# A change to a kernel

A Trainium2 kernel in raw Bass. Each change is traced through the code before it is run; then its result is given, and at the end why.

## The inputs

From the reference program:

~~~python
D_MODEL = 2048
BATCH = 1
SEQ = 256
DEPTH = 2
N_HEADS = 16
HEAD_DIM = D_MODEL // N_HEADS
BRANCH = N_HEADS * HEAD_DIM
PLE_DIM = 256
ROPE_THETA = 10000.0
SB_Q_BLOCK = 128
MOBA_BLOCK = 256
MOBA_TOPK = 3
MOBA_Q_CHUNK = 64
N_A = DEPTH // 2
N_B = DEPTH - N_A
DEEPNORM_ALPHA = (2.0 * DEPTH) ** 0.25
DEEPNORM_BETA = (8.0 * DEPTH) ** -0.25
LN_EPS = 1e-5
NEG_BIG = -1e30
kernel_name = 'yoco_stickbreak_moba_hybrid'
_drawn_inputs = setup_inputs
def setup_inputs(seed: int = 0) -> dict:
    key = jax.random.key(seed)
    ks = jax.random.split(key, 13)
    f32 = jnp.float32
    def nrm(k, shape, scale):
        return jax.random.normal(k, shape, f32) * scale
    return {
        'x': nrm(ks[0], (BATCH, SEQ, D_MODEL), 1.0),
        'p': nrm(ks[1], (DEPTH, BATCH, SEQ, PLE_DIM), 1.0),
        'w_in_a': nrm(ks[2], (N_A, D_MODEL, 4 * BRANCH), D_MODEL ** -0.5),
        'w_out_a': nrm(ks[3], (N_A, BRANCH, D_MODEL), BRANCH ** -0.5 * DEEPNORM_BETA),
        'w_kv': nrm(ks[4], (D_MODEL, 2 * BRANCH), D_MODEL ** -0.5),
        'ln_kv_g': 1.0 + nrm(ks[5], (D_MODEL,), 0.02),
        'ln_kv_b': nrm(ks[6], (D_MODEL,), 0.02),
        'w_in_b': nrm(ks[7], (N_B, D_MODEL, 2 * BRANCH), D_MODEL ** -0.5),
        'w_out_b': nrm(ks[8], (N_B, BRANCH, D_MODEL), BRANCH ** -0.5 * DEEPNORM_BETA),
        'ln_g': 1.0 + nrm(ks[9], (DEPTH, D_MODEL), 0.02),
        'ln_b': nrm(ks[10], (DEPTH, D_MODEL), 0.02),
        'w_ple': nrm(ks[11], (DEPTH, PLE_DIM, D_MODEL), PLE_DIM ** -0.5),
        'w_ple_gate': nrm(ks[12], (DEPTH, D_MODEL, D_MODEL), D_MODEL ** -0.5),
    }
def setup_inputs(seed=0):
    import zlib
    import numpy as np
    out = dict(_drawn_inputs(seed))
    spreads = {}
    factors = {'ln_kv_g': 8.0, 'ln_kv_b': 8.0}
    for name, (base, spread) in spreads.items():
        noise = np.random.default_rng([zlib.crc32(name.encode()), seed]).standard_normal(out[name].shape)
        drawn = base * np.exp(spread * noise) if base else spread * noise
        out[name] = jnp.asarray(drawn.astype(out[name].dtype))
    for name, factor in factors.items():
        out[name] = (out[name] * factor).astype(out[name].dtype)
    return out
~~~

## The kernel

This version passes the check below. Parts that the changes do not touch are left out, as marked.

~~~python
import math
from contextlib import ExitStack
import concourse.bass as bass
import numpy as np
from concourse import mybir
F32 = mybir.dt.float32
F32R = mybir.dt.float32r
BF16 = mybir.dt.bfloat16
ALU = mybir.AluOpType
ACT = mybir.ActivationFunctionType
AX = mybir.AxisListType
P = 128
NEG = -1e30
LN_EPS = 1e-5
COLS = 512
PIECE_K = 2
# ... lines 17 to 22 stand in the diff
    TT = T // P
    KT = D // P
    DH = P
    HG = COLS // DH
    G = D // COLS
    PC = KT // PIECE_K
    HALF = DH // 2
    LAYERS = w_ple.shape[0]
    ALPHA = (2.0 * LAYERS) ** 0.25
    SCALE = 1.0 / math.sqrt(DH)
    SC = 3 * P
    assert TT == 2 and PC == SPLITS and LAYERS == 2 and HG == 4 and G == 4
    N_QKVZ = 0
    N_OUT = [N_QKVZ + 4 * G * PC, 0]
# ... lines 37 to 41 left out
    N_OUT[1] = N_KV + 2 * G * PC
# ... lines 43 to 46 left out
    C_QKVZ = 0
    C_OUT = [C_QKVZ + 4 * G, 0]
# ... lines 49 to 52 left out
    C_OUT[1] = C_KV + 2 * G
    C_GATE[1] = C_OUT[1] + G
    S_X = 0
    S_OUT = [PC, PC + 4 * G]
# ... lines 57 to 63 left out
    with ExitStack() as ctx:
        def sb(name, shape, dt=F32):
            return ctx.enter_context(nc.sbuf_tensor(name, [P, *shape], dt))
        def sem(name):
            return ctx.enter_context(nc.semaphore(name))
# ... lines 69 to 71 left out
        act0 = sb("act0", [2, KT, T], F32R)
        act1 = sb("act1", [2, KT, T], F32R)
        big0 = sb("big0", [TT * D])
        big1_at = nc.sbuf_base
        big1 = sb("big1", [TT * D])
        q_parts = nc.alloc_sbuf_tensor_at("q_parts", [P, 2, HG, T], F32R, offset=big1_at)
        k_parts = nc.alloc_sbuf_tensor_at("k_parts", [P, 2, HG, P], F32R, offset=big1_at + 4 * 2 * HG * T)
        sp_parts = nc.alloc_sbuf_tensor_at("sp_parts", [P, 2, 2, 2, SC], F32R, offset=big1_at)
        w_parts = nc.alloc_sbuf_tensor_at("w_parts", [P, 2, 2, 2, T], F32R, offset=big1_at)
        heads = sb("heads", [3 * HG * T + 2 * 2 * SC])
# ... lines 82 to 88 left out
        ident = sb("ident", [P])
# ... lines 90 to 98 left out
        var_eps = sb("var_eps", [TT])
        minus_half = sb("minus_half", [TT])
        rstd = sb("rstd", [TT])
        shift = sb("shift", [TT])
        neg_max = sb("neg_max", [2, 2 * TT])
        row_sum = sb("row_sum", [2, 2 * TT])
        acc = ctx.enter_context(nc.psum_tensor("acc", [P, 4 * COLS], F32))
# ... lines 106 to 113 stand in the diff
        res = [big1[:, :].rearrange(tokens, t=TT), big0[:, :].rearrange(tokens, t=TT)]
        ple = [big0[:, :].rearrange(tokens, t=TT), big1[:, :].rearrange(tokens, t=TT)]
        HT = HG * T
        kT = heads[:, 0:HT].rearrange("p (h t) -> p h t", t=T)
        qT = heads[:, HT:2 * HT].rearrange("p (h t) -> p h t", t=T)
        prob = heads[:, 2 * HT:2 * HT + 4 * SC].rearrange("p (b h c) -> p b h c", b=2, c=SC)
# ... lines 120 to 125 stand in the diff
        stage_kt = stage[:, :].rearrange("p (k t) -> p k t", t=T)
        stage_tn = stage[:, :].rearrange(tokens, t=TT)
        p_raw = stage[:, 0:PIECE_K * T].rearrange("p (k t) -> p k t", t=T)
        neg_upper_raw, neg_ones_raw = stage[:, 0:P], stage[:, P:2 * P]
        k1_parts = act1[:, :, KT - HG:KT, :]
        w1_parts = k1_parts.rearrange("p s (b h) t -> p s b h t", b=2)
        p_act = act0[:, :, KT - PIECE_K:KT, :]
        p_last = act1[:, :, 0:PIECE_K, :]
        LAST_PARTS = ((0, 0, COLS), (1, 0, COLS // 2), (1, COLS // 2, COLS))
        aux_b = aux[:, :].rearrange("p (b n) -> p b n", n=COLS)
        aux_kt = [aux[:, 0:HT].rearrange("p (k t) -> p k t", t=T),
                  aux[:, HT:2 * HT].rearrange("p (k t) -> p k t", t=T)]
        def acc_of(parity):
            if isinstance(parity, int):
                return acc[:, parity * 2 * COLS:(parity + 1) * 2 * COLS].rearrange(tokens, t=TT)
            return acc[:, bass.ts(parity, 2 * COLS)].rearrange(tokens, t=TT)
# ... lines 142 to 170 left out
        qT_ready = sem("act_qT_ready")
        kT_ready = sem("act_kT_ready")
# ... lines 173 to 178 left out
        q_hi = sem("act_q_hi")
        k_hi = sem("act_k_hi")
        v_hi = sem("act_v_hi")
        weights_hi = sem("act_weights_hi")
        sz_ready = sem("act_sz_ready")
# ... lines 184 to 189 left out
        chunk_evac = sem("dve_chunk_evac")
# ... lines 191 to 196 left out
        k_lo = sem("dve_k_lo")
        v_lo = sem("dve_v_lo")
        weights_lo = sem("dve_weights_lo")
        gated = sem("dve_gated")
# ... lines 201 to 205 left out
        stats_done = sem("dve_stats_done")
        moments_done = sem("dve_moments_done")
        var_done = sem("dve_var_done")
        shift_done = sem("dve_shift_done")
        normed_0 = sem("dve_normed_0")
# ... lines 211 to 216 stand in the diff
        p_kept = sem("act_p_kept")
        last_product = sem("dve_last_product")
        qT_psum = sem("pe_qT_psum")
        kT_psum = sem("pe_kT_psum")
        scores_ready = sem("pe_scores_ready")
# ... lines 222 to 224 left out
        zT_psum = sem("pe_zT_psum")
# ... lines 226 to 229 left out
        def _(sp):
            def load(n, r, matrix, j, c):
                rows = matrix[j * PIECE_K * P:(j + 1) * PIECE_K * P, :]
                cols = rows[:, c * COLS:(c + 1) * COLS] if isinstance(c, int) else rows[:, bass.ts(c, COLS)]
                if not isinstance(n, int) or n >= RAWS:
# ... lines 235 to 243 stand in the diff
                    rows = slice((j * PIECE_K + i) * P, (j * PIECE_K + i + 1) * P)
                    sp.dma_start(x_raw[:, PIECE_K * j + i], xt[rows, :]).then_inc(x_sem, 16)
                    sp.dma_start(raw[:, j, i], wa[rows, 0:COLS]).then_inc(w_sem, 16)
            for j in range(RAWS, PC):
                sp.dma_start(x_raw[:, PIECE_K * j:PIECE_K * (j + 1), :],
                             xt[j * PIECE_K * P:(j + 1) * PIECE_K * P, :].rearrange("(k p) t -> p k t", p=P)) \
                    .then_inc(x_landed[j], 16)
                load(j, j, wa, j, 0)
# ... lines 252 to 279 stand in the diff
                sp.dma_start(out[:, bass.ts(c, COLS)].rearrange("(t p) n -> p t n", p=P),
                             columns(res[1], c)).then_inc(out_stored, 16)
            for i, (t, lo, hi) in enumerate(LAST_PARTS):
                sp.wait_ge(x2_ready, 2 * G + i)
                sp.dma_start(out[t * P:(t + 1) * P, (G - 1) * COLS + lo:(G - 1) * COLS + hi],
                             columns(res[1], G - 1)[:, t, lo:hi]).then_inc(out_stored, 16)
            sp.wait_ge(out_stored, 16 * (G - 1 + len(LAST_PARTS)))
        @block.gpsimd
        def _(pool):
# ... lines 289 to 317 left out
            pool.wait_ge(piece_used, 1)
# ... lines 319 to 323 left out
            pool.wait_ge(act_ready, S_OUT[0] + G)
# ... lines 325 to 331 left out
            with pool.Fori(0, G) as g:
                pool.wait_ge(qT_ready, g + (G + 1))
                pool.wait_ge(scores_ready, g * 2 + 2 * G)
                nc.gpsimd.tensor_copy(qT[:, :, 0:P], quarter(q_all, g)[:, :, 0:P]).then_inc(q_group_ready, 1)
# ... lines 336 to 341 left out
            pool.wait_ge(act_ready, S_OUT[1] + G)
# ... lines 343 to 345 left out
        def _(act):
            def split(n, r):
                act.wait_ge(w_landed[r % RAWS], n * 4 + (16 - 4 * (r % RAWS)))
                if not isinstance(n, int) or n >= SPLITS:
                    act.wait_ge(piece_used, n - SPLITS + 1)
                nc.scalar.activation(w_hi[:, r], raw[:, r % RAWS], ACT.Copy).then_inc(hi_ready, 1)
            def pieces(n, base, after=None, count=PC, before=None):
                for j in range(count):
                    for step in (before or {}).get(j, ()):
                        step()
                    if not isinstance(n, int) or n + j + SPLITS < PIECES:
                        split(n + (j + SPLITS), (base + j) % SPLITS)
                    for step in (after or {}).get(j, ()):
                        step()
# ... lines 360 to 375 stand in the diff
            def stick_weights_hi(k, b):
                act.wait_ge(w_ready, k * 2 + (b + 1))
# ... lines 378 to 384 stand in the diff
                nc.scalar.activation(q1_parts[:, 0], quarter(q_all, k - G)[:, :, P:T], ACT.Copy).then_inc(q_hi, 1)
            def values_hi_b(k, n_end):
                act.wait_ge(piece_used, n_end)
                act.wait_ge(scores_ready, k * 2 + 2)
                nc.scalar.activation(v1_parts[:, 0], acc_of(1)[:, 0], ACT.Copy).then_inc(v_hi, 1)
            def exp_abs(k, b):
# ... lines 391 to 393 left out
                nc.scalar.activation(prob[:, b], prob[:, b], ACT.Exp, scale=-1.0).then_inc(exp_done, 1)
# ... lines 395 to 397 left out
                    nc.scalar.activation(prob[:, b], prob[:, b], ACT.Ln, bias=1.0).then_inc(ln_done, 1)
            def softplus_hi(k, b):
                act.wait_ge(sp_ready, k * 2 + (b + 1))
                nc.scalar.activation(sp_parts[:, 0, b], prob[:, b], ACT.Copy).then_inc(sp_hi, 1)
            def stick_weights(k, b):
# ... lines 403 to 416 stand in the diff
                    for h in range(2):
                        lo, hi = (0, P) if t == 0 else (P, SC)
                        i = 2 * t + h
                        last = nc.scalar.activation(prob[:, b, h, lo:hi], aux_b[:, 2 * b + h, lo:hi], ACT.Exp,
                                                    bias=neg_max[:, b, i:i + 1],
                                                    accum_out=row_sum[:, b, i:i + 1])
                last.then_inc(probs_raw, 1)
            def probsT_copies(k, b):
                act.wait_ge(probsT_psum, (k - G) * 2 + (b + 1))
                s = scores_of(b)
                nc.scalar.activation(prob[:, b, :, T:SC], s[:, :, T:SC], ACT.Copy).then_inc(w_ready, 1)
                nc.scalar.activation(w1_parts[:, 0, b], s[:, :, 0:T], ACT.Copy).then_inc(weights_hi, 1)
            for j in range(RAWS):
                for i, (x_sem, w_sem, x_done, w_done) in enumerate((
# ... lines 431 to 436 left out
                    nc.scalar.activation(w_hi[:, j, i], raw[:, j, i], ACT.Copy).then_inc(w_done, 1)
            for j in range(RAWS, PC):
                act.wait_ge(x_landed[j], 16)
                part = slice(PIECE_K * j, PIECE_K * (j + 1))
                nc.scalar.activation(act0[:, 0, part], x_raw[:, part], ACT.Copy).then_inc(act_hi, 1)
# ... lines 442 to 444 left out
            nc.scalar.activation(neg_ones[:, :], neg_ones_raw, ACT.Copy).then_inc(masks_done, 1)
            def after_k(k):
                return {4: [lambda: q_copies(k)]}
# ... lines 448 to 455 left out
            def gate_group(k):
                return {2: [lambda: silu_z_group(k)], 3: [lambda: gated_hi(k, k)]}
# ... lines 458 to 467 left out
            def split_p(layer):
                act.wait_ge(p_landed, 16 * (layer + 1))
                act.wait_ge(piece_used, N_OUT[layer])
                nc.scalar.activation(p_act[:, 0], p_raw, ACT.Copy).then_inc(p_hi, 1)
            def ple_out(layer, c):
                act.wait_ge(piece_used, N_PLE[layer] + c + 1)
                src = (aux if c < 2 else acc)[:, (c % 2) * 2 * COLS:(c % 2 + 1) * 2 * COLS]
                nc.scalar.activation(columns(ple[layer], c), src.rearrange(tokens, t=TT), ACT.Copy) \
                    .then_inc(ple_evac, 1)
            def normalise(k, src, dst):
                act.wait_ge(shift_done, k + 1)
                nc.scalar.activation(dst[:, 1], src[:, 1], ACT.Identity, bias=shift[:, 1:2],
                                     scale=rstd[:, 1:2]).then_inc(normed_1, 1)
# ... lines 481 to 483 left out
            def sigmoid_gate(layer, c, parity):
                act.wait_ge(piece_used, c * PC + (N_GATE[layer] + PC))
# ... lines 486 to 489 left out
                nc.scalar.activation(stage_tn, acc_of(parity), ACT.Sigmoid).then_inc(sig_ready, 1)
# ... lines 491 to 493 left out
            def keep_p():
                act.wait_ge(p_ready, LAYERS)
                act.wait_ge(piece_used, N_PLE[1])
                nc.scalar.activation(p_last, p_act.bitcast(F32), ACT.Copy).then_inc(p_kept, 1)
            def out_ple_gate(layer, after_out):
# ... lines 499 to 514 left out
                if layer:
                    pieces(n + (G - 1) * PC, n, count=1)
                    for t in range(TT):
                        act.wait_ge(*((tile_0_done, LAYERS + 1) if t == 0 else (piece_used, N_LAST)))
# ... lines 519 to 551 left out
        def _(dve):
# ... lines 553 to 556 left out
            def pieces(n, base, after=None, count=PC, before=None):
                for j in range(count):
                    for step in (before or {}).get(j, ()):
                        step()
                    if not isinstance(n, int) or n + j + SPLITS < PIECES:
                        split(n + (j + SPLITS), (base + j) % SPLITS)
                    for step in (after or {}).get(j, ()):
                        step()
            def operand_lo(s, dst, src, c):
                dve.wait_ge(act_hi, s + 1)
                nc.vector.tensor_tensor(quarter(dst[:, 1], c), src, quarter(dst[:, 0], c).bitcast(F32),
                                        ALU.subtract).then_inc(act_ready, 1)
# ... lines 569 to 574 stand in the diff
                                               op0=ALU.max, op1=ALU.add).then_inc(sp_raw, 1)
                dve.wait_ge(sp_raw, k * 2 + (b + 1))
                for h in range(2):
                    diagonal = prob[:, b, h].rearrange("p (s c) -> p s c", c=P)[:, 0:3:2]
                    last = nc.vector.tensor_tensor(diagonal, diagonal,
                                                   past[:, :].unsqueeze(1).broadcast_to((P, 2, P)), ALU.mult)
                last.then_inc(sp_ready, 1)
            def mask_scores(k, b, mask):
                blocks = scores_of(b).rearrange("p h (s c) -> p h s c", c=P)[:, :, 0:3:2]
                nc.vector.tensor_tensor(blocks, blocks, mask[:, :].unsqueeze(1).unsqueeze(1).broadcast_to((P, 2, 2, P)),
                                        ALU.add).then_inc(masked, 1)
            def mask_stick(k, b):
                dve.wait_ge(cum_ready, k * 2 + (b + 1))
# ... lines 588 to 600 stand in the diff
                                        ALU.subtract).then_inc(v_lo, 1)
            def stick_weights_lo(k, b):
                dve.wait_ge(weights_hi, k * 2 + (b + 1))
                nc.vector.tensor_tensor(w_parts[:, 1, b], prob[:, b, :, 0:T], w_parts[:, 0, b].bitcast(F32),
                                        ALU.subtract).then_inc(weights_lo, 1)
            def softplus_lo(k, b):
                dve.wait_ge(sp_hi, k * 2 + (b + 1))
                nc.vector.tensor_tensor(sp_parts[:, 1, b], prob[:, b], sp_parts[:, 0, b].bitcast(F32),
                                        ALU.subtract).then_inc(sp_lo, 1)
            def gate_group(k, c, sz):
                dve.wait_ge(sz_ready, k + 1)
                dve.wait_ge(pv_done, k * 2 + 2)
                o = aux[:, :].rearrange("p (b s n) -> p b s n", b=2, s=2)[:, :, 0]
                nc.vector.tensor_tensor(gt.rearrange("p (b h) t -> p b (h t)", b=2), o,
                                        sz.rearrange("p (b h) t -> p b (h t)", b=2), ALU.mult).then_inc(gated, 1)
            def gated_lo(k, c, s):
                operand_lo(s, act1, gt, c)
            for j in range(RAWS):
                for i, (x_hi, w_hi_done, x_done, w_done) in enumerate((
# ... lines 620 to 625 left out
                    nc.vector.tensor_tensor(w_lo[:, j, i], raw[:, j, i], w_hi[:, j, i].bitcast(F32), ALU.subtract) \
                        .then_inc(w_done, 1)
            for j in range(RAWS, PC):
                dve.wait_ge(act_hi, j + 1)
                part = slice(PIECE_K * j, PIECE_K * (j + 1))
                nc.vector.tensor_tensor(act0[:, 1, part], x_raw[:, part], act0[:, 0, part].bitcast(F32),
                                        ALU.subtract).then_inc(act_ready, 1)
# ... lines 633 to 640 stand in the diff
            def evacuate_v(n, parity, dst):
                dve.wait_ge(piece_used, n + PC)
                nc.vector.tensor_scalar(dst[:, 1], acc_of(parity)[:, 1], 1.0, None, ALU.mult).then_inc(chunk_evac, 1)
# ... lines 644 to 660 stand in the diff
            pieces(n + PC, 0, z_steps(G - 1, n + PC))
            def add_residual(layer, c, used):
                dve.wait_ge(piece_used, N_OUT[layer] + used)
                dve.wait_ge(res_landed[c], 16 * (layer + 1))
                r = columns(res[layer], c)
                nc.vector.scalar_tensor_tensor(out=r, in0=r, scalar=ALPHA, in1=acc_of(c % 2),
                                               op0=ALU.mult, op1=ALU.add).then_inc(chunk_evac, 1)
                dve.wait_ge(chunk_evac, C_OUT[layer] + c + 1)
                statistics(r, c)
            def add_last_residual(layer):
# ... lines 671 to 673 left out
                for t, (done, count, added) in enumerate((
                        (tile_0_done, layer + 1, tile_0_added),
                        (piece_used, N_PLE[layer], chunk_evac))):
                    dve.wait_ge(done, count)
                    nc.vector.scalar_tensor_tensor(out=r[:, t], in0=r[:, t], scalar=ALPHA, in1=acc_of(c % 2)[:, t],
                                                   op0=ALU.mult, op1=ALU.add).then_inc(added, 1)
                    dve.wait_ge(added, layer + 1 if t == 0 else C_OUT[layer] + G)
# ... lines 681 to 687 left out
            def find_shift(k):
# ... lines 689 to 695 left out
                nc.vector.scalar_tensor_tensor(out=shift[:, :], in0=moments[:, :, 0], scalar=-1.0, in1=rstd[:, :],
                                               op0=ALU.mult, op1=ALU.mult).then_inc(shift_done, 1)
                dve.wait_ge(shift_done, k + 1)
            def normalise(src, dst):
                nc.vector.tensor_scalar(dst[:, 0], src[:, 0], rstd[:, 0:1], shift[:, 0:1],
                                        ALU.mult, ALU.add).then_inc(normed_0, 1)
# ... lines 702 to 717 left out
            def gain_and_offset(layer, c):
# ... lines 719 to 724 left out
                nc.vector.tensor_tensor(x1, x1, row(gain), ALU.mult).then_inc(gained, 1)
                dve.wait_ge(gained, e + 1)
                nc.vector.tensor_tensor(x1, x1, row(offset), ALU.add).then_inc(x1_ready, 1)
            def add_ple(layer, c):
# ... lines 729 to 732 left out
                nc.vector.tensor_tensor(stage_tn, stage_tn, columns(ple[layer], c), ALU.mult).then_inc(chunk_evac, 1)
                dve.wait_ge(chunk_evac, c + (C_GATE[layer] + 1))
# ... lines 735 to 737 left out
                else:
                    nc.vector.tensor_tensor(stage_tn, r, stage_tn, ALU.add).then_inc(x2_sum, 1)
                    dve.wait_ge(x2_sum, e + 1)
                    nc.vector.tensor_scalar(r, stage_tn, 1.0, None, ALU.mult).then_inc(x2_ready, 1)
# ... lines 742 to 744 left out
            def out_ple_gate(layer, after_out):
# ... lines 746 to 750 left out
                turned = [[lambda c=c: full_quarter(k + c, c, c % 2, layer, s + c), lambda c=c: full_lo(s + c, c)]
# ... lines 752 to 765 left out
                if layer:
# ... lines 767 to 770 left out
                    for i, (t, lo, hi) in enumerate(LAST_PARTS):
# ... lines 772 to 774 left out
                        nc.vector.tensor_tensor(gate, aux_b[:, i, lo:hi], gate, ALU.mult).then_inc(last_product, 1)
# ... lines 776 to 778 left out
            def rotate(n_end, parity):
                dve.wait_ge(piece_used, n_end)
                src = acc_of(parity).rearrange("p t (h d) -> p t h d", d=DH)
                first, second = src[:, :, :, 0:HALF], src[:, :, :, HALF:DH]
# ... lines 783 to 785 left out
                nc.vector.tensor_tensor(rope_tmp[:, :, :, 0:HALF], second, sin, ALU.mult).then_inc(rope_mul, 1)
                nc.vector.tensor_tensor(rope_tmp[:, :, :, HALF:DH], first, sin, ALU.mult).then_inc(chunk_evac, 1)
            def rotate_end(k, c_evac):
                dve.wait_ge(rope_mul, k + 1)
                dve.wait_ge(chunk_evac, c_evac)
# ... lines 791 to 822 left out
            def divide(k, b):
# ... lines 824 to 827 left out
                for t, (lo, hi) in enumerate(((0, P), (P, SC))):
                    part = prob[:, b, :, lo:hi]
                    last = nc.vector.tensor_tensor(
# ... lines 831 to 833 left out
            def queries_lo_b(k):
                dve.wait_ge(q_hi, k + 1)
                nc.vector.tensor_tensor(q1_parts[:, 1], quarter(q_all, k - G)[:, :, P:T],
                                        q1_parts[:, 0].bitcast(F32), ALU.subtract).then_inc(q_lo, 1)
            def keys_lo_b(k):
                dve.wait_ge(k_hi, k + 1)
                nc.vector.tensor_tensor(k1_parts[:, 1], aux_kt[1], k1_parts[:, 0].bitcast(F32),
                                        ALU.subtract).then_inc(k_lo, 1)
            def values_lo_b(k):
                dve.wait_ge(v_hi, k + 1)
                nc.vector.tensor_tensor(v1_parts[:, 1], acc_of(1)[:, 0], v1_parts[:, 0].bitcast(F32),
                                        ALU.subtract).then_inc(v_lo, 1)
            def probs_lo(k, b):
                dve.wait_ge(weights_hi, k * 2 + (b + 1))
                nc.vector.tensor_tensor(w1_parts[:, 1, b], scores_of(b)[:, :, 0:T], w1_parts[:, 0, b].bitcast(F32),
                                        ALU.subtract).then_inc(weights_lo, 1)
# ... lines 850 to 868 left out
        def _(pe):
            def piece(n, r, operand, tiles, out_banks, first, final, by_token=False, halves=False):
# ... lines 871 to 876 left out
                for i, t in sorted(order, key=lambda it: it[1]) if by_token else order:
# ... lines 878 to 881 left out
                    dst = out_banks[:, t]
# ... lines 883 to 885 left out
                    mm = nc.tensor.matmul(dst, lo, w_hi[:, r, i], start=False, stop=end)
                    if by_token and t == 0 and end:
                        mm.then_inc(tile_0_done, 1)
                mm.then_inc(piece_used, 1)
            def chunk(n, base, operand, parity, c, quarters=None, after=None, last=False):
                if not isinstance(c, int) or c >= 2:
                    pe.wait_ge(chunk_evac, c - 1)
                for j in range(PC):
                    halves = quarters == S_X and j < RAWS
                    if quarters == S_X:
                        if not halves:
                            pe.wait_ge(act_ready, j + 1)
                    elif quarters is not None and j % 2 == 0:
                        pe.wait_ge(act_ready, quarters + j // 2 + 1)
                    piece(n + j, (base + j) % SPLITS, operand, range(PIECE_K * j, PIECE_K * (j + 1)),
                          acc_of(parity), j == 0, j == PC - 1, by_token=last and j == PC - 1, halves=halves)
                    for step in (after or {}).get(j, ()):
                        step()
            def transposes(src, dst, signal):
                for i in range(HG):
                    for t in range(TT):
# ... lines 907 to 926 stand in the diff
                pe.wait_ge(k_lo, k + 1)
# ... lines 928 to 934 stand in the diff
                pe.wait_ge(sp_lo, k * 2 + (b + 1))
                for i, h in enumerate((2 * b, 2 * b + 1)):
                    s, (hi, lo) = aux_b[:, h], (sp_parts[:, part, b, i] for part in range(2))
                    for dst, lhs, rhs in ((s[:, 0:SC], neg_upper, hi), (s[:, 0:SC], neg_upper, lo),
                                          (s[:, P:T], neg_ones, hi[:, T:SC]), (s[:, P:T], neg_ones, lo[:, T:SC])):
                        mm = nc.tensor.matmul(dst, lhs[:, :], rhs, start=False, stop=True,
                                              skip_group_check=True)
                mm.then_inc(cum_ready, 1)
            def weigh_values(k, b, v_chunk, v_parts, v, w_parts):
# ... lines 944 to 946 left out
                pe.wait_ge(chunk_evac, v_chunk + 1)
                for i in range(2):
                    head = slice((2 * b + i) * P, (2 * b + i + 1) * P)
                    o = aux_b[:, 2 * b, i * T:(i + 1) * T]
                    three_passes(o, lambda part: v_parts[:, part, head], lambda part: w_parts[:, part, b, i], i == 0)
# ... lines 952 to 990 stand in the diff
            def ln_turn(k, c, pair, layer, src):
                pe.wait_ge(normed_0, k + 1)
                pe.wait_ge(normed_1, k + 1)
                transposes(src if c is None else columns(src, c), aux_kt[pair], lnT_psum)
            def out_projection(layer, after_out):
                for i, (c, j) in enumerate(OUT_ORDER):
                    n = N_OUT[layer] + i
                    if j == 0:
                        pe.wait_ge(chunk_evac, C_OUT[layer] + c - 1)
                    if c == 0 and j % 2 == 0:
                        pe.wait_ge(act_ready, S_OUT[layer] + j // 2 + 1)
                    piece(n, n % SPLITS, act1, range(PIECE_K * j, PIECE_K * (j + 1)), acc_of(c % 2),
                          j == 0, j == PC - 1, by_token=i == G * PC - 1)
                    for step in after_out.get(i, ()):
                        step()
            def ple_and_gate(layer):
# ... lines 1007 to 1015 left out
                for c in range(G - layer):
                    n = N_PLE[layer] + c
                    if c >= 2:
                        pe.wait_ge(chunk_evac, C_OUT[layer] + c + 1)
# ... lines 1020 to 1031 left out
                with pe.Fori(1, G - layer) as c:
                    chunk(c * PC + n, n, act0, c % 2, c + c0,
                          after={3: [lambda: x2_turn(c - 1)]} if layer == 0 else None)
# ... lines 1035 to 1038 left out
            def last_ple_product():
# ... lines 1040 to 1042 left out
                for bank, (t, lo, hi) in enumerate(LAST_PARTS):
                    for i in range(PIECE_K):
                        p_hi_t, p_lo_t = (p_last[:, s, i, t * P:(t + 1) * P] for s in range(2))
                        dst = aux_b[:, bank, lo:hi]
                        nc.tensor.matmul(dst, p_hi_t, w_hi[:, r, i, lo:hi], start=i == 0, stop=False)
                        nc.tensor.matmul(dst, p_hi_t, w_lo[:, r, i, lo:hi], start=False, stop=False)
                        mm = nc.tensor.matmul(dst, p_lo_t, w_hi[:, r, i, lo:hi], start=False, stop=i == PIECE_K - 1)
                    mm.then_inc(last_ple, 1)
            def x2_turn(c):
# ... lines 1052 to 1058 stand in the diff
                    pe.wait_ge(full_ready, c + G)
                ln_turn(c + G, None, 1, 0, v_or_z)
            def q_turn_b(c):
                pe.wait_ge(roped, c + 1)
                if isinstance(c, int) and c == 0:
                    pe.wait_ge(act_ready, S_X2 + G)
                else:
                    pe.wait_ge(qT_ready, c + G)
                transposes(roped_rows, aux_kt[0], qT_psum)
            def z_turn_b(c):
                pe.wait_ge(chunk_evac, c + (C_Z + 1))
                pe.wait_ge(sz_ready, c + G)
                transposes(v_or_z, aux_kt[0], zT_psum)
            def k_turn_b(k):
                pe.wait_ge(roped, k + 1)
                pe.wait_ge(gated, k)
                transposes(roped_rows, aux_kt[1], kT_psum)
            def query_scores(k, b):
                pe.wait_ge(kT_ready, k + 1)
                pe.wait_ge(q_group_ready, (k - G) + 1)
                pe.wait_ge(q_lo, k + 1)
                pe.wait_ge(k_lo, k + 1)
                for h in (2 * b, 2 * b + 1):
# ... lines 1082 to 1084 left out
                    mm = three_passes(s[:, P:SC], lambda i, h=h: q1_parts[:, i, h],
                                      lambda i, h=h: k1_parts[:, i, h], False)
                mm.then_inc(scores_ready, 1)
            def probs_turn(k, b):
                pe.wait_ge(probs_ready, (k - G) * 2 + (b + 1))
                for i in range(2):
                    for s in range(3):
                        mm = nc.tensor.transpose(aux_b[:, 2 * b + i, s * P:(s + 1) * P],
                                                 prob[:, b, i, s * P:(s + 1) * P], ident[:, :])
                mm.then_inc(probsT_psum, 1)
            chunk(N_Q, N_Q, act1, 0, C_Q, quarters=S_X2,
                  after={2: [lambda: x2_turn(G - 1)], 6: [lambda: ln_step(0)]})
            with pe.Fori(1, G) as c:
                chunk(c * PC + N_Q, N_Q, act1, c % 2, c + C_Q,
                      after={2: [lambda: q_turn_b(c - 1)], 5: [lambda: ln_step(c)]})
# ... lines 1100 to 1110 left out
            pe.wait_ge(sz_ready, 2 * G)
# ... lines 1112 to 1151 left out
~~~

## The check

Each version is built for the chip and then run in the instruction-level simulator with its race detector on. The run must end, and the outputs must be finite and agree with the reference within bounds. A version can fail by a data race, a semaphore race, a deadlock, NaN or inf, wrong values, a read of memory that it has not written, or a refusal by the build. The simulator fills memory that was never written with NaN and refuses most reads of bytes that still belong to an earlier tile.

## Change 1, to the kernel above

~~~diff
--- before.py
+++ after.py
@@ -17,6 +17,8 @@
 RAWS = 4
 SPLITS = 8
 WARM_UPS = 14
+SQUARE = 32
+MOVED = 16 * (P // SQUARE) ** 2
 def build(nc, xt, x, pt, w_in_a, w_out_a, w_kv, w_in_b, w_out_b, w_ple, w_ple_gate,
           ln_rows, ln_cols, rope, out):
     D, T = xt.shape
@@ -106,8 +108,10 @@
         aux = ctx.enter_context(nc.psum_tensor("aux", [P, 4 * COLS], F32))
         x2_spill = nc.dram_tensor("x2_spill", [T, D], F32).ap()
         tokens = "p (t n) -> p t n"
-        qn, kn, vn_a, zn_a = (big0[:, i * TT * COLS:(i + 1) * TT * COLS].rearrange(tokens, t=TT)
-                              for i in range(4))
+        qn, kn, vn_a, zn = (big0[:, i * TT * COLS:(i + 1) * TT * COLS] for i in range(4))
+        vn_a = vn_a.rearrange(tokens, t=TT)
+        q_scaled = qn.rearrange("p (h t) -> p h t", t=T)
+        k_own = kn[:, 0:HG * P].rearrange("p (h t) -> p h t", t=P)
         q_all = big0[:, :].rearrange("p (h t) -> p h t", t=T)
         sz_all = big1[:, :].rearrange("p (h t) -> p h t", t=T)
         x_raw = big1[:, :].rearrange("p (k t) -> p k t", t=T)
@@ -120,6 +124,13 @@
         gt = heads[:, 2 * HT + 4 * SC:].rearrange("p (h t) -> p h t", t=T)
         gain = heads[:, 0:D]
         offset = heads[:, D:2 * D]
+        NS = P // SQUARE
+        def squares(ap):
+            return ap.rearrange("p (a x c) -> p x a c", a=NS, c=SQUARE)
+        def by_square(ap):
+            return ap.rearrange("p h (t a c) -> p (h t) a c", a=NS, c=SQUARE)
+        kT_x, qT_x, gt_x = (squares(ap) for ap in (heads[:, 0:HT], heads[:, HT:2 * HT], heads[:, 2 * HT + 4 * SC:]))
+        sz_a = zn.rearrange("p (h t) -> p h t", t=T)
         rope_tmp = heads[:, 0:HT].rearrange("p (t h d) -> p t h d", t=TT, d=DH)
         roped_out = heads[:, 2 * HT:3 * HT].rearrange("p (t h d) -> p t h d", t=TT, d=DH)
         roped_rows = heads[:, 2 * HT:3 * HT].rearrange(tokens, t=TT)
@@ -211,6 +222,9 @@
         full_ready = sem("dve_full_ready")
         x2_sum = sem("dve_x2_sum")
         x2_ready = sem("dve_x2_ready")
+        q_moved = sem("dma_q_moved")
+        k_moved = sem("dma_k_moved")
+        z_moved = sem("dma_z_moved")
         piece_used = sem("pe_piece_used")
         tile_0_done = sem("pe_tile_0_done")
         last_ple = sem("pe_last_ple")
@@ -235,9 +249,27 @@
                     sp.wait_ge(lo_ready, n - RAWS + 1)
                 sp.dma_start(raw[:, r % RAWS], cols.rearrange("(k p) n -> p k n", p=P)) \
                     .then_inc(w_landed[r % RAWS], 16)
-            def load_chunk(n, base, matrix, c):
+            def load_chunk(n, base, matrix, c, after=None):
                 for j in range(PC):
                     load(n + j, (base + j) % SPLITS, matrix, j, c)
+                    for step in (after or {}).get(j, ()):
+                        step()
+            def exchange(turned, count, dst, src, moved, group):
+                if group == 0:
+                    sp.wait_ge(turned, count)
+                rows = slice(group * SQUARE, (group + 1) * SQUARE)
+                for g in range(NS):
+                    sp.dma_start(dst[g * SQUARE:(g + 1) * SQUARE, group * HT // NS:(group + 1) * HT // NS],
+                                 src[rows, g * HT // NS:(g + 1) * HT // NS]).then_inc(moved, 16)
+            def q_exchange(c, first=PC // 2 - 1):
+                return {first + i: [lambda i=i: exchange(chunk_evac, c + 1, heads[:, HT:2 * HT], qn, q_moved, i)]
+                        for i in range(NS)}
+            def k_exchange(c, first=PC // 2 - 1):
+                return {first + i: [lambda i=i: exchange(chunk_evac, c + 1, heads[:, 0:HT], kn, k_moved, i)]
+                        for i in range(NS)}
+            def z_exchange(c, first=PC // 2 - 1):
+                return {first + i: [lambda i=i: exchange(chunk_evac, c + 1, heads[:, 2 * HT + 4 * SC:], zn, z_moved, i)]
+                        for i in range(NS)}
             wa = w_in_a[0]
             for j in range(RAWS):
                 for i, (x_sem, w_sem) in enumerate(((x_half_landed[j], w_half_landed[j]), (x_landed[j], w_landed[j]))):
@@ -252,28 +284,30 @@
             load_chunk(PC, 0, wa, G)
             with sp.Fori(0, G - 1) as g:
                 n = g * (4 * PC) + 2 * PC
-                load_chunk(n, 0, wa, g + 2 * G)
-                load_chunk(n + PC, 0, wa, g + 3 * G)
+                load_chunk(n, 0, wa, g + 2 * G, q_exchange(g * 4))
+                load_chunk(n + PC, 0, wa, g + 3 * G, k_exchange(g * 4 + 1))
                 load_chunk(n + 2 * PC, 0, wa, g + 1)
-                load_chunk(n + 3 * PC, 0, wa, g + 1 + G)
-            load_chunk(N_OUT[0] - 2 * PC, 0, wa, 3 * G - 1)
-            load_chunk(N_OUT[0] - PC, 0, wa, 4 * G - 1)
-            def load_out_ple_gate(layer, w_out):
+                load_chunk(n + 3 * PC, 0, wa, g + 1 + G, z_exchange(g * 4 + 3))
+            load_chunk(N_OUT[0] - 2 * PC, 0, wa, 3 * G - 1, q_exchange(4 * G - 4))
+            load_chunk(N_OUT[0] - PC, 0, wa, 4 * G - 1, k_exchange(4 * G - 3))
+            def load_out_ple_gate(layer, w_out, after):
                 n = N_OUT[layer]
                 for i, (c, j) in enumerate(OUT_ORDER):
                     load(n + i, (n + i) % SPLITS, w_out, j, c)
+                    for step in after.get(i, ()):
+                        step()
                 for c in range(G - layer):
                     load(N_PLE[layer] + c, (N_PLE[layer] + c) % SPLITS, w_ple[layer], 0, c)
                 with sp.Fori(0, G) as c:
                     load_chunk(c * PC + N_GATE[layer], N_GATE[layer], w_ple_gate[layer], c)
-            load_out_ple_gate(0, w_out_a[0])
+            load_out_ple_gate(0, w_out_a[0], z_exchange(4 * G - 1, PC + PC // 2 - 1))
             with sp.Fori(0, 2 * G) as c:
                 load_chunk(c * PC + N_Q, N_Q, w_in_b[0], c)
             with sp.Fori(0, G) as g:
                 n = g * (2 * PC) + N_KV
                 load_chunk(n, N_KV, w_kv, g)
                 load_chunk(n + PC, N_KV, w_kv, g + G)
-            load_out_ple_gate(1, w_out_b[0])
+            load_out_ple_gate(1, w_out_b[0], {})
             load(N_LAST, N_LAST % SPLITS, w_ple[1], 0, G - 1)
             with sp.Fori(0, G - 1) as c:
                 sp.wait_ge(x2_ready, c + (G + 1))
@@ -360,16 +394,16 @@
             def operand_hi(dst, src, c):
                 nc.scalar.activation(quarter(dst[:, 0], c), src, ACT.Copy).then_inc(act_hi, 1)
             def copy_qT(k, dst):
-                act.wait_ge(qT_psum, k + 1)
+                act.wait_ge(qT_psum, k - (G - 1))
                 nc.scalar.activation(dst, aux_kt[0], ACT.Copy, scale=SCALE).then_inc(qT_ready, 1)
             def q_copies(k):
-                act.wait_ge(qT_psum, k + 1)
-                nc.scalar.activation(qT[:, :, P:T], aux_kt[0][:, :, P:T], ACT.Copy, scale=SCALE).then_inc(qT_ready, 1)
-                nc.scalar.activation(q_parts[:, 0], aux_kt[0], ACT.Copy, scale=SCALE).then_inc(q_hi, 1)
+                act.wait_ge(q_moved, k * MOVED + MOVED)
+                nc.scalar.activation(by_square(q_scaled), qT_x, ACT.Copy, scale=SCALE).then_inc(qT_ready, 1)
+                nc.scalar.activation(by_square(q_parts[:, 0]), qT_x, ACT.Copy, scale=SCALE).then_inc(q_hi, 1)
             def k_copies(k):
-                act.wait_ge(kT_psum, k + 1)
-                nc.scalar.activation(kT[:, :, P:T], aux_kt[1][:, :, P:T], ACT.Copy).then_inc(kT_ready, 1)
-                nc.scalar.activation(k_parts[:, 0], aux_kt[1][:, :, 0:P], ACT.Copy).then_inc(k_hi, 1)
+                act.wait_ge(k_moved, k * MOVED + MOVED)
+                nc.scalar.activation(by_square(k_own), kT_x[:, 1::TT], ACT.Copy).then_inc(kT_ready, 1)
+                nc.scalar.activation(by_square(k_parts[:, 0]), kT_x[:, 0::TT], ACT.Copy).then_inc(k_hi, 1)
             def values_hi(k):
                 act.wait_ge(piece_used, k * (4 * PC) + 3 * PC)
                 nc.scalar.activation(v_parts[:, 0], acc_of(0)[:, 0], ACT.Copy).then_inc(v_hi, 1)
@@ -378,7 +412,7 @@
                 act.wait_ge(cum_ready, k * 2 + 2)
                 nc.scalar.activation(w_parts[:, 0, b], prob[:, b, :, 0:T], ACT.Copy).then_inc(weights_hi, 1)
             def k_copies_b(k):
-                act.wait_ge(kT_psum, k + 1)
+                act.wait_ge(kT_psum, k - (G - 1))
                 nc.scalar.activation(kT[:, :, 0:P], aux_kt[1][:, :, 0:P], ACT.Copy).then_inc(kT_ready, 1)
                 nc.scalar.activation(k1_parts[:, 0], aux_kt[1], ACT.Copy).then_inc(k_hi, 1)
             def queries_hi_b(k):
@@ -403,14 +437,15 @@
                 act.wait_ge(masked, k * 2 + (b + 1))
                 nc.scalar.activation(prob[:, b], scores_of(b), ACT.Exp).then_inc(w_ready, 1)
             def silu_z(k, dst, src):
-                act.wait_ge(zT_psum, k + 1)
+                act.wait_ge(zT_psum, k - (G - 1))
                 nc.scalar.activation(dst, src, ACT.Silu).then_inc(sz_ready, 1)
             def gated_hi(k, c):
                 act.wait_ge(gated, k + 1)
                 operand_hi(act1, gt, c)
             def silu_z_group(k):
                 act.wait_ge(act_ready, k + S_OUT[0])
-                silu_z(k, gt, aux[:, :].rearrange("p (b s n) -> p b s n", b=2, s=2)[:, :, 1])
+                act.wait_ge(z_moved, k * MOVED + MOVED)
+                nc.scalar.activation(by_square(sz_a), gt_x, ACT.Silu).then_inc(sz_ready, 1)
             def softmax_exp(k, b):
                 act.wait_ge(neg_max_ready, (k - G) * 2 + (b + 1))
                 for t in range(TT):
@@ -569,6 +604,11 @@
             def evacuate(n_end, parity, dst):
                 dve.wait_ge(piece_used, n_end)
                 nc.vector.tensor_scalar(dst, acc_of(parity), 1.0, None, ALU.mult).then_inc(chunk_evac, 1)
+            def turn_squares(n_end, parity, dst):
+                dve.wait_ge(piece_used, n_end)
+                nc.vector.transpose(dst.rearrange("q (p h t c) -> q t h p c", p=NS, h=HG, t=TT),
+                                    acc_of(parity).rearrange("q t (h p c) -> q t h p c", p=NS, h=HG)) \
+                    .then_inc(chunk_evac, 1)
             def softplus(k, b):
                 dve.wait_ge(ln_done, k * 2 + (b + 1))
                 nc.vector.scalar_tensor_tensor(out=prob[:, b], in0=scores_of(b), scalar=0.0, in1=prob[:, b],
@@ -588,13 +628,13 @@
                 mask_scores(k, b, not_past)
             def queries_lo(k):
                 dve.wait_ge(q_hi, k + 1)
-                nc.vector.scalar_tensor_tensor(out=q_parts[:, 1], in0=aux_kt[0], scalar=SCALE,
-                                               in1=q_parts[:, 0].bitcast(F32), op0=ALU.mult, op1=ALU.subtract) \
+                dve.wait_ge(qT_ready, k + 1)
+                nc.vector.tensor_tensor(q_parts[:, 1], q_scaled, q_parts[:, 0].bitcast(F32), ALU.subtract) \
                     .then_inc(q_lo, 1)
             def keys_lo(k):
                 dve.wait_ge(k_hi, k + 1)
-                nc.vector.tensor_tensor(k_parts[:, 1], aux_kt[1][:, :, 0:P], k_parts[:, 0].bitcast(F32),
-                                        ALU.subtract).then_inc(k_lo, 1)
+                nc.vector.tensor_tensor(by_square(k_parts[:, 1]), kT_x[:, 0::TT],
+                                        by_square(k_parts[:, 0]).bitcast(F32), ALU.subtract).then_inc(k_lo, 1)
             def values_lo(k):
                 dve.wait_ge(v_hi, k + 1)
                 nc.vector.tensor_tensor(v_parts[:, 1], acc_of(0)[:, 0], v_parts[:, 0].bitcast(F32),
@@ -633,8 +673,10 @@
                 split(j, j)
             def chunk_end(n, parity, dst):
                 return {PC - 1: [lambda: evacuate(n + PC, parity, dst)]}
+            def squares_end(n, parity, dst):
+                return {PC - 1: [lambda: turn_squares(n + PC, parity, dst)]}
             def k_steps(k, n):
-                return {4: [lambda: queries_lo(k)]} | chunk_end(n, 1, kn)
+                return {4: [lambda: queries_lo(k)]} | squares_end(n, 1, kn)
             def v_steps(k, n):
                 return {2: [lambda: keys_lo(k)], 5: [lambda: softplus(k, 0)], 6: [lambda: softplus(k, 1)],
                         7: [lambda: softplus_lo(k, 0), lambda: values_lo(k), lambda: evacuate_v(n, 0, vn_a)]}
@@ -644,17 +686,17 @@
             def z_steps(k, n):
                 return {0: [lambda: softplus_lo(k, 1)], 2: [lambda: mask_stick(k, 0)], 3: [lambda: mask_stick(k, 1)],
                         4: [lambda: stick_weights_lo(k, 0)], 5: [lambda: stick_weights_lo(k, 1)]} \
-                    | chunk_end(n, 1, zn_a)
+                    | squares_end(n, 1, zn)
             def gate_steps(k):
-                return {2: [lambda: gate_group(k, k, gt)], 3: [lambda: gated_lo(k, k, k + S_OUT[0])]}
+                return {2: [lambda: gate_group(k, k, sz_a)], 3: [lambda: gated_lo(k, k, k + S_OUT[0])]}
             dve.wait_ge(consts_done, 12)
-            pieces(0, 0, chunk_end(0, 0, qn))
+            pieces(0, 0, squares_end(0, 0, qn))
             pieces(PC, 0, k_steps(0, PC))
             with dve.Fori(0, G - 1) as g:
                 n = g * (4 * PC) + 2 * PC
                 pieces(n, 0, v_steps(g, n))
                 pieces(n + PC, 0, z_steps(g, n + PC))
-                pieces(n + 2 * PC, 0, gate_steps(g) | chunk_end(n + 2 * PC, 0, qn))
+                pieces(n + 2 * PC, 0, gate_steps(g) | squares_end(n + 2 * PC, 0, qn))
                 pieces(n + 3 * PC, 0, k_steps(g + 1, n + 3 * PC))
             n = N_OUT[0] - 2 * PC
             pieces(n, 0, v_steps(G - 1, n))
@@ -907,20 +949,14 @@
                         mm = nc.tensor.transpose(dst[:, i, t * P:(t + 1) * P], src[:, t, i * P:(i + 1) * P],
                                                  ident[:, :])
                 mm.then_inc(signal, 1)
-            def q_turn(k, c):
-                pe.wait_ge(chunk_evac, c + 1)
-                if not isinstance(k, int) or k > 0:
-                    pe.wait_ge(gated, k)
-                transposes(qn, aux_kt[0], qT_psum)
-            def k_turn(k, c):
-                pe.wait_ge(chunk_evac, c + 1)
-                transposes(kn, aux_kt[1], kT_psum)
             def three_passes(dst, lhs, rhs, start):
                 for i, (a, b) in enumerate(((0, 0), (0, 1), (1, 0))):
                     mm = nc.tensor.matmul(dst, lhs(a), rhs(b), start=start and i == 0, stop=True,
                                           skip_group_check=True)
                 return mm
             def key_scores(k, b):
+                if not isinstance(k, int) or k > 0:
+                    pe.wait_ge(gated, k)
                 pe.wait_ge(qT_ready, k + 1)
                 pe.wait_ge(kT_ready, k + 1)
                 pe.wait_ge(q_lo, k + 1)
@@ -928,7 +964,7 @@
                 for h in (2 * b, 2 * b + 1):
                     s = aux_b[:, h]
                     three_passes(s[:, 0:T], lambda i, h=h: k_parts[:, i, h], lambda i, h=h: q_parts[:, i, h], True)
-                    mm = nc.tensor.matmul(s[:, T:SC], kT[:, h, P:T], qT[:, h, P:T], start=False, stop=True,
+                    mm = nc.tensor.matmul(s[:, T:SC], k_own[:, h], q_scaled[:, h, P:T], start=False, stop=True,
                                           skip_group_check=True)
                 mm.then_inc(scores_ready, 1)
             def cumulate(k, b):
@@ -952,39 +988,27 @@
                     mm = nc.tensor.matmul(o[:, P:T], v[:, 1, head], prob[:, b, i, T:SC], start=False, stop=True,
                                           skip_group_check=True)
                 mm.then_inc(pv_done, 1)
-            def z_turn(k, c):
-                pe.wait_ge(chunk_evac, c + 1)
-                for i in range(HG):
-                    for t in range(TT):
-                        bank = aux_b[:, 2 * (i // 2) + 1]
-                        at = (i % 2) * T + t * P
-                        mm = nc.tensor.transpose(bank[:, at:at + P], zn_a[:, t, i * P:(i + 1) * P], ident[:, :])
-                mm.then_inc(zT_psum, 1)
-            def after_k(k, c):
-                return {4: [lambda: q_turn(k, c - 1)]}
             def after_v(k, c):
-                return {2: [lambda: k_turn(k, c - 1)], 4: [lambda: key_scores(k, 0)],
+                return {4: [lambda: key_scores(k, 0)],
                         5: [lambda: key_scores(k, 1)]}
             def after_z(k, c):
                 return {2: [lambda: cumulate(k, 0)], 3: [lambda: cumulate(k, 1)],
                         6: [lambda: weigh_values(k, 0, c - 1, v_parts, vn_a, w_parts)],
                         7: [lambda: weigh_values(k, 1, c - 1, v_parts, vn_a, w_parts)]}
-            def z_step(k, c):
-                return {2: [lambda: z_turn(k, c)]}
             pe.wait_ge(consts_done, 3)
             for _ in range(WARM_UPS):
                 nc.tensor.matmul(aux[:, 0:P], neg_ones_raw, neg_ones_raw, start=True, stop=True)
             pe.wait_ge(consts_done, 12)
             chunk(0, 0, act0, 0, 0, quarters=S_X)
-            chunk(PC, 0, act0, 1, 1, after=after_k(0, 1))
+            chunk(PC, 0, act0, 1, 1)
             pe.wait_ge(masks_done, 1)
             with pe.Fori(0, G - 1) as g:
                 n = g * (4 * PC) + 2 * PC
                 c = g * 4 + 2
                 chunk(n, 0, act0, 0, c, after=after_v(g, c))
                 chunk(n + PC, 0, act0, 1, c + 1, after=after_z(g, c + 1))
-                chunk(n + 2 * PC, 0, act0, 0, c + 2, after=z_step(g, c + 1))
-                chunk(n + 3 * PC, 0, act0, 1, c + 3, after=after_k(g + 1, c + 3))
+                chunk(n + 2 * PC, 0, act0, 0, c + 2)
+                chunk(n + 3 * PC, 0, act0, 1, c + 3)
             c = C_OUT[0] - 2
             chunk(c * PC, 0, act0, 0, c, after=after_v(G - 1, c))
             chunk((c + 1) * PC, 0, act0, 1, c + 1, after=after_z(G - 1, c + 1))
@@ -1052,7 +1076,7 @@
                 pe.wait_ge(x2_ready, c + 1)
                 pe.wait_ge(act_ready, c + S_X2)
                 transposes(stage_tn, aux_kt[0], x2T_psum)
-            out_projection(0, z_step(G - 1, C_OUT[0] - 1))
+            out_projection(0, {})
             ple_and_gate(0)
             def ln_step(c):
                 if not isinstance(c, int):
~~~

### Trace

1. Hunks in order.
- Constants: SQUARE=32, MOVED=16·4²=256.
- Views of big0: flat `qn, kn, vn_a, zn` (1024 columns each), `q_scaled` over qn, `k_own` over kn[0:512].
- Views of heads: `kT_x, qT_x, gt_x`; `sz_a` over zn.
- Semaphores q_moved, k_moved, z_moved.
- SP: 16 square DMAs per exchange, hooked into the loads.
- ACT: q_copies, k_copies and silu_z_group read the exchanged data; the layer-B waits lose G.
- DVE: `turn_squares` for q, k, z; new queries_lo and keys_lo; gate reads `sz_a`.
- PE: q_turn, k_turn and z_turn go; `gated` moves into key_scores.

2. Values of the two-stage transpose. acc holds token 32a+c' of tile t at column h*128+p*32+r. A 32×32 block transpose puts it at partition 32a+r, column p*256+h*64+t*32+c'. `exchange` copies source rows of group a, columns g*256 on, to partitions g*32 on, columns a*256 on. Partition 32g+r then holds feature 32g+r, at a*256+h*64+t*32+c. `squares` reads (a x c) with x=2h+t, strides x 32, a 256, c 1, shape [128,8,4,32]. `by_square` writes h*256+t*128+a*32+c. These agree. Keys: `kT_x[:, 1::TT]` takes odd x, tile 1, which the old kT[:, h, P:T] was; `0::TT` takes tile 0 for k_parts. Both sides are [128,4,4,32].

3. Is each operand legal? turn_squares has four free dims on the output (strides 32, 64, 256, 1) and a PSUM input of 1024 contiguous words over two banks. The Trainium skill's SBUF page gives operands a 4-D layout with a separate channel count, and its VectorE page describes 32×32 block transposes by DVE. It does not say how fp32 or a four-dim view is taken by the builder, so a refusal remains a small open risk. keys_lo has three free dims (4,4,32), as many as `mask_scores` already uses. The DMAs move 32 partitions by 1 KiB contiguous, fp32 to fp32, with no PSUM side.

4. Semaphore values. Group k posts 16 DMAs of 16, so 256; ACT waits `k * MOVED + MOVED`: 256, 512, ..., 1024. Every wait is for all the DMAs so far, so a partial count cannot pass. Can the next group's increments arrive early? q(k+1) is issued after chunk_evac 4(k+1)+1, and DVE ran queries_lo(k), which waits q_hi k+1, before that evacuation. Evacuations run q, k, v, z: chunk 0, 1, 2, 3, so the counts g*4, g*4+1, g*4+3 and 12, 13, 15 fit.

5. Deadlock through the load ring. `load` of piece m needs lo_ready m-3, that is, piece m-4 split. For z(g) the last square goes out after the load of n+3PC+6, so it needs the split of n+3PC+2. In the gate chunk (base n+2PC) step 2 splits exactly n+2PC+2+8, and the `after` step 2 (silu, gate_group) follows the split. It closes with nothing to spare. For k: the last square follows load n+PC+6 and needs split n+PC+2; DVE keys_lo is at step 2, after that split. ACT's position for k_copies is in omitted lines. For q: load 2PC+6 needs split 2PC+2, while q_copies at step 4 comes after split 2PC+4. Last z: first=11, so i=11..14; load N_OUT+14 needs split N_OUT+10, which is step 2 of the out projection. PE's pieces up to there need only early quarters if OUT_ORDER begins in order; its definition is omitted.

6. Does SP's block on group 0 starve PE? z group 0 comes after load n+3PC+3, so everything the z chunk and the next need to advance is loaded. The required evacuation follows DVE's split at step 7 of the z chunk. No cycle.

7. WAR on qn. q_copies overwrites qn through `q_scaled`; the DMAs read qn, and all have completed at q_moved 256(k+1). PE then reads `q_scaled` and waits `qT_ready`; DVE's queries_lo has the added `qT_ready` wait. turn_squares q(k+1) writes qn after gate_group(k), which waited pv_done 2k+2, later than key_scores(k) on PE. Ordered.

8. kn and kT. ACT writes k_own after k_moved is full. keys_lo waits only k_hi, but it reads kT_x and k_parts, not k_own. The next k evacuation follows softplus(k,1), downstream of scores_ready and so of PE's reads. The exchange into kT follows that evacuation and so keys_lo(k) and both ACT copies.

9. gt and zn. The z exchange fills gt; silu reads it and writes sz_a over zn after all DMA reads of zn. gate_group waits sz_ready before overwriting gt. z(k+1) exchanges after an evacuation that DVE issues behind gated_lo(k), which waited act_hi. sz_a of group 3 in big0 is read before act_ready S_OUT+4, which PE awaits ahead of the products that let ple_out write big0.

10. Removed waits. q_turn's `gated` wait protected aux against DVE's read of o, and q_copies' old wait for `qT_psum` ordered ACT's q_parts write after weigh_values read w_parts (same big1 bytes). The PE chunk waits chunk_evac c-1 itself, so acc needs no turn wait.

11. Counters in layer B. qT_psum, kT_psum and zT_psum lose G increments; copy_qT, k_copies_b and silu_z wait `k - (G - 1)`, so k=4 gives 1. qT_ready, kT_ready and sz_ready still rise once per layer-A group, so `qT_ready, g + (G + 1)` and `sz_ready, c + G` stand. Start flags in key_scores are unchanged: the first of three passes clears each bank, then s[:, T:SC] overwrites clear bits.

12. Weighing. No fault is found. The riskiest access is the ACT write of q_parts over w_parts without PE's old order; the chain through `dve.wait_ge(pv_done, k * 2 + 2)` and q_moved closes it. What remains is a builder refusal of the transpose view, or an omitted ACT step that makes the exact ring margin fail. The forecast is a pass.

Verdict before the run: it passes the check (chance of passing: 77 in 100).

### Result

The version passed the check. It also gave the right result on a Trainium2 chip.

## Why change 1 passed

A near version deadlocked:

~~~text
DeadlockException: Deadlock detected!
simulate(): machine quiescent with 6 timeline(s) still parked — deadlock:
  Core 0: PE waits for DVE, DVE waits for ACT, ACT waits for PE.
  The program has branches, so an instruction said to be still to come may never run.
  Core 0: PE is stuck at I-6446 (EventSemaphore, just before kernel.py:949): dve_normed_0 (Sem181) is 5 and must be >= 6. DVE I-3576 (TensorScalarPtr, kernel.py:742) would add 1, but comes 2 instructions after I-3575, where DVE is stuck; 4 more instructions would add to it.
[cut]
~~~

From that version to this one:

~~~diff
--- before.py
+++ after.py
@@ -395,5 +395,5 @@
                 nc.scalar.activation(quarter(dst[:, 0], c), src, ACT.Copy).then_inc(act_hi, 1)
             def copy_qT(k, dst):
-                act.wait_ge(qT_psum, k + 1)
+                act.wait_ge(qT_psum, k - (G - 1))
                 nc.scalar.activation(dst, aux_kt[0], ACT.Copy, scale=SCALE).then_inc(qT_ready, 1)
             def q_copies(k):
@@ -413,5 +413,5 @@
                 nc.scalar.activation(w_parts[:, 0, b], prob[:, b, :, 0:T], ACT.Copy).then_inc(weights_hi, 1)
             def k_copies_b(k):
-                act.wait_ge(kT_psum, k + 1)
+                act.wait_ge(kT_psum, k - (G - 1))
                 nc.scalar.activation(kT[:, :, 0:P], aux_kt[1][:, :, 0:P], ACT.Copy).then_inc(kT_ready, 1)
                 nc.scalar.activation(k1_parts[:, 0], aux_kt[1], ACT.Copy).then_inc(k_hi, 1)
@@ -438,5 +438,5 @@
                 nc.scalar.activation(prob[:, b], scores_of(b), ACT.Exp).then_inc(w_ready, 1)
             def silu_z(k, dst, src):
-                act.wait_ge(zT_psum, k + 1)
+                act.wait_ge(zT_psum, k - (G - 1))
                 nc.scalar.activation(dst, src, ACT.Silu).then_inc(sz_ready, 1)
             def gated_hi(k, c):
~~~

The change deletes `q_turn`, `k_turn` and `z_turn`, the layer-A incrementers of `qT_psum`, `kT_psum` and `zT_psum`: four increments each are gone. Layer B still counts groups from G, as `quarter(q_all, k - G)` shows, so its waits had to fall by G = 4. `act.wait_ge(qT_psum, k - (G - 1))` does this: k = 4 asks for 1, the increment that `q_turn_b(0)` posts. The kT and zT waits match.

The near version kept `k + 1`. At k = 4 it asks for 5 while only 1 can have been posted. The message fits: PE needs `dve_normed_0` >= 6, which is `ln_step(1)`, calling `ln_turn(c + G, ...)` with k = 5 at step 5 of the c = 1 chunk. `q_turn_b(0)` ran at step 2, so qT_psum is 1. DVE waits for ACT and ACT for PE. ACT's exact wait is cut from the message; it is likely the qT_psum one. The kT and zT waits would starve in the same way later (not run).

The deciding rule, that a `wait_ge` target must not exceed the count its remaining producers can post while the waiting engine is parked, comes from the code. The reused buffers stay ordered through full `MOVED` counts and the chain from `pv_done` through `gate_group` to the next q evacuation.

The trace in hindsight. Step 11 decided the case: it gave "k=4 gives 1", exactly the difference from the near version, and kept the targets of qT_ready and sz_ready.

Recounted and sound: 16 DMAs of 16 make 256; load n+3PC+6 needs split n+3PC+2, which step 2 of the gate chunk provides; the last z square needs split N_OUT+10.

Step 5 rested on the omitted ACT hooks and OUT_ORDER; step 8 on the unprinted exp wait behind `ln_done`; step 9 partly on the omitted last gate steps. The pass settles step 3's doubt that the builder might refuse the four-dim fp32 transpose view, and step 5's exact ring margin in the simulator; the chip run gave the right result too.

To carry over. When a change removes some producers of a counting semaphore that later code goes on using, recount every remaining wait on it against the increments still posted. Check also which waits went with the removed blocks and where each ordering is now carried.
